# Transformer layer: gated linear and sparse attention, then gated feed-forward

A Trainium2 kernel in Tile, and a series of changes to it. Each change is traced through the code, then its result is given.

The kernel projects 256 tokens with `proj`, runs `gla_mix` and `nsa_mix` as side generators between the projection matmuls, adds the `w_out` product to the input in `h_sb`, and ends with a gated feed-forward in eleven blocks of 512. TensorE multiplies most float32 operands split into a high and a low part, three matmuls per product, and the feed-forward uses seven products instead of eight for chosen pairs of row blocks. `drive` interleaves the main generators with `urgent`, `later` and `background` work; `background` writes weight sums to DRAM through `sum_rows`. Large tiles share the 22 slots of tag `g4`, and all PSUM tiles share the 8 slots of tag `bank`. Tile derives the semaphores from tile accesses, and `tc.issue_after` adds a few ordering edges.

## The inputs

The reference program's inputs, by name, type and shape:

~~~text
x: float32 [1, 256, 2048]
attn_norm_g: float32 [1, 2048]
w_in: float32 [1, 2048, 5672]
gla_conv_w: float32 [1, 4, 2048]
gla_gate_w2: float32 [1, 16, 512]
gla_gate_b: float32 [1, 512]
gla_norm_g: float32 [1, 256]
nsa_q_norm_g: float32 [1, 128]
nsa_kc_norm_g: float32 [1, 128]
nsa_ks_norm_g: float32 [1, 128]
nsa_kw_norm_g: float32 [1, 128]
cmp_k_pos: float32 [1, 32, 128]
cmp_k_w1: float32 [1, 4096, 128]
cmp_k_w2: float32 [1, 128, 128]
cmp_v_pos: float32 [1, 32, 128]
cmp_v_w1: float32 [1, 4096, 128]
cmp_v_w2: float32 [1, 128, 128]
w_out: float32 [1, 2048, 2048]
ffn_norm_g: float32 [1, 2048]
w_gate: float32 [1, 2048, 5632]
w_up: float32 [1, 2048, 5632]
w_down: float32 [1, 5632, 2048]
~~~

## The kernel

This version passes the check below. Parts that the changes do not touch are left out, as marked.

~~~python
from contextlib import ExitStack, nullcontext
import concourse.bass as bass
import concourse.tile as tile
from concourse import mybir
from concourse._compat import with_exitstack
from concourse.masks import make_identity
F32 = mybir.dt.float32
F32R = mybir.dt.float32r
BF16 = mybir.dt.bfloat16
AF = mybir.ActivationFunctionType
ALU = mybir.AluOpType
AX = mybir.AxisListType
P = 128
S = 256
NT = S // P
D = 2048
KT = D // P
DFF = 5632
FB = 512
NFB = DFF // FB
EPS = 1e-6
NEG = -1e30
ISQ = 128.0 ** -0.5
NCMP = 15
TAU = 16.0
WARM = (3, 2, 1)
LINE = 256
LEVELS = (1, 2, 4, 8, 16, 32, 64)
MASKED = LEVELS[1:]
M_UP, M_LOW = len(MASKED), len(MASKED) + 1
C_LR, C_GO, C_NQ, C_KC, C_KS, C_KW, C_NG = 2048, 2064, 3088, 4112, 4624, 5136, 5648
# ... lines 32 to 36 left out
):
    nc = tc.nc
    act, mm = nc.scalar.activation, nc.tensor.matmul
    TT, TS, STT = nc.vector.tensor_tensor, nc.vector.tensor_scalar, nc.vector.scalar_tensor_tensor
    kp = ctx.enter_context(tc.tile_pool(name="kp", bufs=1))
    gp = ctx.enter_context(tc.tile_pool(name="gp", bufs=1))
    pp = ctx.enter_context(tc.tile_pool(name="pp", bufs=8, space=bass.MemoryType.PSUM))
    dp = ctx.enter_context(tc.tile_pool(name="dp", bufs=1, space=bass.MemoryType.DRAM))
    cp = tc.alloc_tile_pool(name="cp", bufs=1)
    s1p = tc.alloc_tile_pool(name="s1p", bufs=1)
    s2p = tc.alloc_tile_pool(name="s2p", bufs=1)
    wp = tc.alloc_tile_pool(name="wp", bufs=2)
    n_tiles = [0]
    def slot(pool, tag, bufs, align=None):
        def f(shape, dt=F32):
            n_tiles[0] += 1
            return pool.tile([P] + list(shape), dt, tag=tag, bufs=bufs, name=f"{tag}_{n_tiles[0]}", align_bytes=align)
        return f
    gx = slot(s2p, "gx", 2, LINE)
    g4, g2, g1, small = slot(gp, "g4", 22, LINE), slot(s2p, "g2", 13), slot(s1p, "g1", 7), slot(s1p, "sm", 12)
    def bank():
        n_tiles[0] += 1
        return pp.tile([P, 512], F32, tag="bank", name=f"bank_{n_tiles[0]}")
    def behind(op):
        return tc.issue_after(op.ins) if op is not None else nullcontext()
    def f32(t):
        return t.bitcast(F32)
    urgent, later, background = [], [], []
    asleep = {}
    def side():
        for task in urgent:
            asleep[task] = max(asleep.get(task, 0) - 1, 0)
        for queue in (urgent, later):
            while True:
                task = next((t for t in (urgent if queue is urgent else later[:1]) if not asleep.get(t)), None)
                if task is None:
                    break
                try:
# ... lines 75 to 78 left out
    def drain(queue):
        while queue:
            for _ in queue.pop(0):
                pass
    def drive(mains, pace):
        credit = 0.0
        for m in mains:
            for units in m:
                count[0] += units
                if background and 0 < rate[0] <= count[0]:
                    count[0] = 0
                    if next(background[0], None) is None:
                        background.pop(0)
                credit += units
                while credit >= pace:
                    side()
                    credit -= pace
    count, rate = [0], [0]
    last = {}
    def weight(tag, nk, w, bufs, dt=F32R):
        n_tiles[0] += 1
        if tag == "raw":
            t = wp.tile([P, 4 * 536], dt, tag=tag, bufs=bufs, name=f"{tag}_{n_tiles[0]}")
            return t[:, :nk * w].rearrange("p (k w) -> p k w", w=w)
        line = LINE // 4
        t = wp.tile([P, 2, 9 * line], dt, tag=tag, bufs=bufs, name=f"{tag}_{n_tiles[0]}", align_bytes=LINE)
        return t[:, :nk, :w]
    def load(src, nk, w):
        r = weight("raw", nk, w, 3, F32)
        last["dma"] = nc.sync.dma_start(r, src)
        return r
    def split(r, nk, w, k0=0, fine=False):
        res = []
        for k in range(k0, nk, 2):
            h, o = weight("hi", 2, w, 4), weight("lo", 2, w, 4)
            for i, n in ((0, 1), (1, 1)) if fine else ((0, 2),):
                act(h[:, i:i + n], r[:, k + i:k + i + n], AF.Copy)
                last["d"] = TT(o[:, i:i + n], r[:, k + i:k + i + n], f32(h[:, i:i + n]), ALU.subtract)
            res += [(h[:, 0], o[:, 0]), (h[:, 1], o[:, 1])]
        return res
    def fetch(mat, k0, nk, c0, w):
        return load(mat[k0 * P:(k0 + nk) * P, c0:c0 + w].rearrange("(k p) w -> p k w", p=P), nk, w)
    xv = x.rearrange("(t p) d -> p t d", p=P)
    NQ = 4
    def load_x(q):
        xt = g4([NT, 512])
        nc.sync.dma_start(xt, xv[:, :, q * 512:(q + 1) * 512])
        return xt
# ... lines 127 to 139 left out
    W0 = 528
    rows0, rows, rows2 = g1([P]), g1([P]), g1([P])
    w2b = cp.tile([P, 512], F32, name="w2b")
    gng = cp.tile([P, 256], F32, name="gng")
    cw2 = cp.tile([P, 2, P], F32, name="cw2")
    x_sb, first = [g4([NT, 512])], [weight("raw", 4, W0, 3, F32)]
    for c in range(2):
        k = slice(2 * c, 2 * c + 2)
# ... lines 148 to 159 left out
    x_sb += [load_x(2), load_x(3)]
    warm = g1([2, P])
    nc.vector.memset(warm, 0.0)
    act(g1([P]), warm[:, 0, :], AF.Silu)
    wb = bank()
    def warm_up(n):
        for _ in range(n):
            mm(wb[:, :256], warm[:, 0, :], warm, start=True, stop=True)
    warm_up(WARM[0])
    ident = kp.tile([P, P], F32, name="ident")
    make_identity(nc, ident)
    mhalf = kp.tile([P, 16], F32, name="mhalf")
    nc.gpsimd.memset(mhalf, -0.5)
    def transpose(o, i, n=P):
        return nc.tensor.transpose(o, i, ident[:n, :n])
    def rsqrt_(o, i):
        nc.gpsimd.tensor_tensor(o, i, mhalf[:i.shape[0], :i.shape[1]], ALU.pow)
    done = set()
    cols = kp.tile([P, 164], F32, name="cols")
# ... lines 179 to 184 left out
    kgain = cp.tile([P, 3], F32, name="kgain")
    def cols_rest():
# ... lines 187 to 199 left out
        done.add("cols")
    def flip(src, q, gcol, hi, lo, pairs=range(2), between=None):
        for pair in pairs:
            p = bank()
# ... lines 204 to 208 left out
            for group in ((0,), (1,)) if between else ((0, 1),):
# ... lines 210 to 217 left out
                if between:
                    between(group[0])
    def squares(src, q, ss):
        for t in range(NT):
            junk = g2([512])
            act(junk, src[:, t, :], AF.Square, accum_out=ss[:, t, q:q + 1])
    def rms(out, ss):
        ms = small([NT])
        nc.vector.tensor_reduce(ms, ss, AX.X, ALU.add)
        TS(ms, ms, 1.0 / D, EPS, ALU.mult, ALU.add)
        rsqrt_(out, ms)
    def chunk(banks, xh, xl, ws, first_, end, parts=((0, 512),), t_first=False, onto=False):
        order = [(k, t) for k in range(4) for t in range(NT)]
        if t_first:
# ... lines 232 to 241 left out
    first_rest = iter(())
    def proj(c0, evac, parts=((0, 512),), start=None):
        w = parts[-1][0] + parts[-1][1]
        banks = [[bank()[:, :pw] for _ in range(NT)] for _, pw in parts]
        ws = start(0) if start else None
        for q in range(NQ):
            if not start:
                ws = split(fetch(wi, 4 * q, 4, c0, w), 4, w)
            for i, u in enumerate(chunk(banks, n_h[q], n_l[q], ws, q == 0, q == 3, parts)):
                yield u
                if start and q == 0 and i == 5:
                    with behind(last["mm"]):
                        next(first_rest)
                if start and i == (12 if q == 0 else 6) and q < 3:
                    with behind(last["mm"] if q == 0 else None):
                        nxt = start(q + 1)
            if start and q < 3:
                ws = nxt
        evac(banks)
    ssx = cp.tile([P, NT, NQ], F32, name="ssx")
    rx = cp.tile([P, NT], F32, name="rx")
    rx2 = cp.tile([P, NT], F32, name="rx2")
# ... lines 264 to 266 left out
        def one(i):
            with behind(have_cols), behind(last["a"]), behind(last["d"]):
                last["a"] = act(h[:, i], r[:, i], AF.Copy)
                last["d"] = TT(o[:, i], r[:, i], f32(h[:, i]), ALU.subtract)
            res.append((h[:, i], o[:, i]))
# ... lines 272 to 312 left out
    lrT = cp.tile([P, S], F32, name="lrT")
    nc.gpsimd.memset(lrT, 1.0)
    gout = [g4([NT, 512]) for _ in range(2)]
    def ev_go(b):
        def f(banks):
            if b == 0:
                lr = small([NT, 16])
                for t in range(NT):
                    TS(lr[:, t, :], banks[0][t][:, 0:16], rx[:, t:t + 1], None, ALU.mult)
            for t in range(NT):
                at = 0
                for bk in banks:
                    src = bk[t][:, 16:] if b == 0 and at == 0 else bk[t]
                    n = src.shape[1]
                    act(gout[b][:, t, at:at + n], src, AF.Silu, scale=rx[:, t:t + 1])
                    at += n
            if b == 0:
                later.append(gla_gate(lr))
        return f
    lmask = cp.tile([P, len(MASKED) + 2, P], F32, name="lmask")
    cneg = cp.tile([P, 2, P], BF16, name="cneg")
    identb = cp.tile([P, P], BF16, name="identb")
    mneg = cp.tile([P, NT, NCMP], F32, name="mneg")
    mone = cp.tile([P, NT, NCMP], F32, name="mone")
    def affine(ap, pattern, base, cm, fill=0.0):
        nc.gpsimd.affine_select(
            out=ap, in_=ap, pattern=pattern, compare_op=ALU.is_ge, fill=fill, base=base, channel_multiplier=cm)
    def constants():
        nc.gpsimd.memset(lmask, 1.0)
        affine(lmask[:, M_UP, :], [[1, P]], -1, -1)
        affine(lmask[:, M_LOW, :], [[-1, P]], -1, 1)
        for li, l in enumerate(MASKED):
            nb = P // (2 * l)
            v = lmask[:, li, :].rearrange("p (b h i) -> p b h i", h=2, i=l)
            for half, row0 in ((1, 0), (0, l)):
                affine(v[:, :, half, :], [[-2 * l, nb], [0, l]], -row0, 1)
                affine(v[:, :, half, :], [[2 * l, nb], [0, l]], row0 + l - 1, -1)
        cnegf = g1([2, P])
        nc.gpsimd.memset(cnegf, 0.0)
        affine(cnegf, [[0, 2], [-1, P]], 0, 1, NEG)
        nc.vector.tensor_copy(cneg, cnegf)
        nc.vector.tensor_copy(identb, ident)
        nc.gpsimd.memset(mneg, 0.0)
        affine(mneg, [[P, NT], [-16, NCMP]], -31, 1, NEG)
        nc.gpsimd.memset(mone, 1.0)
        affine(mone, [[P, NT], [-16, NCMP]], -31, 1, 0.0)
# ... lines 359 to 392 left out
    v_sb = [g4([1024]) for _ in range(NT)]
    def turn_pair(src, pair):
        p = bank()
        for j in range(2):
            for t in range(NT):
                c = (2 * pair + j) * P
                transpose(p[:, j * S + t * P:j * S + (t + 1) * P], src[:, t, c:c + P])
            yield
        return p.rearrange("p (j s) -> p j s", j=2)
    def scaled(banks):
        u = g4([NT, 512])
        for t in range(NT):
            act(u[:, t, :], banks[0][t], AF.Copy, scale=rx[:, t:t + 1])
        return u
# ... lines 407 to 418 left out
    def ev_conv(ct, dst):
        def f(banks):
            urgent.append(conv(scaled(banks), ct, dst))
        return f
    def to_qk(near, far):
        def f(pair, y):
            act(near[:, pair, 0 if near is kk else 1], y[:, :, 0:P], AF.Silu)
            act(far[:, pair, 0 if far is qq else 1], y[:, :, S - 1:P - 1:-1], AF.Silu)
            done.add((near is kk, pair))
            yield
        return f
    def to_v(b):
        def f(pair, y):
            v = g2([2, S])
            act(v[:, :, 0:P], y[:, :, 0:P], AF.Silu)
            act(v[:, :, P:], y[:, :, S - 1:P - 1:-1], AF.Silu)
            done.add(("v", 2 * b + pair))
            urgent.append(turn_v(2 * b + pair, v))
            yield
        return f
    def turn_v(pair, v):
        yield 26
        p = bank()
        for t in range(NT):
            for c in range(2):
                transpose(p[:, t * S + c * P:t * S + (c + 1) * P], v[:, c, t * P:(t + 1) * P])
            yield
        for t in range(NT):
            nc.scalar.copy(v_sb[t][:, pair * 2 * P:(pair + 1) * 2 * P], p[:, t * S:(t + 1) * S])
        v_ready.add(pair)
# ... lines 449 to 453 left out
        def cut(a, l):
            return a.rearrange("p b h (n r i) -> p (b h n) r i", r=2, i=l)
        def blocks(a):
            return a.rearrange("p (b n) i -> p b n i", b=2)
# ... lines 458 to 487 left out
    def gla_scores(h, res):
# ... lines 489 to 492 left out
        todo += [(e[l][:, 0, hh], e[l][:, 1, hh]) for l in LEVELS] + [(e["off"][:, 0, hh], e["off"][:, 1, hh])]
        def pick(to, m, src):
            nc.vector.copy_predicated(to, lmask[:, m, :].bitcast(mybir.dt.uint32), src)
        for at in range(0, len(todo), 4):
# ... lines 497 to 550 left out
    def in_parts(hi, lo, ps):
        act(hi, ps, AF.Copy)
        last["d"] = TT(lo, ps, f32(hi), ALU.subtract)
    def put_mix(i, js, ts, ps):
        in_parts(m_h[i][:, js, ts], m_l[i][:, js, ts], ps)
    def gla_mix():
        res = [{} for _ in range(4)]
        while not all((i, pair) in done for i in (False, True) for pair in range(2)) or not all(("v", i) in done for i in range(4)):
            yield
        yield from gla_decay(0, GAP0)
        for _ in range(6):
            yield
        nxt = iter(())
        for h in range(4):
            if h == 1:
                nxt = gla_decay(1, GAP1)
            if h == 2:
                yield from nxt
            for _ in gla_scores(h, res[h]):
                yield
                next(nxt, None)
            if h > 1:
                while h - 2 not in v_ready:
                    yield
                yield from gla_out(h - 2, res[h - 2])
        for h in (2, 3):
            while h not in v_ready:
                yield
            for _ in range(4):
                yield
            yield from gla_out(h, res[h])
    st = {}
    def ev_kc(banks):
        urgent.append(turn_kc(scaled(banks)))
    def turn_kc(u):
        yield 20
        st["uT"] = g4([2, 2, S])
        for pair in range(2):
            ps = yield from turn_pair(u, pair)
            nc.scalar.copy(st["uT"][:, pair], ps)
        later.insert(1 if later else 0, compress())
    def ev_kv(br):
        def f(banks):
            if br == 0:
                for name, shape in (("kh", [2, 2, S]), ("kl", [2, 2, S]), ("vh", [2, NT, S]), ("vl", [2, NT, S])):
                    st[name] = g4(shape, F32R)
            if br == 1:
                gate = st["gate"] = cp.tile([P, NT, 24], F32, name="gate")
            for t in range(NT):
                keys, pv = (banks[0][t][:, :S], banks[0][t][:, S:]) if br == 0 else (banks[0][t], banks[1][t][:, :S])
                vh = st["vh"][:, br, t, :]
                act(vh, pv, AF.Copy, scale=rx[:, t:t + 1])
                STT(st["vl"][:, br, t, :], pv, rx[:, t:t + 1], f32(vh), ALU.mult, ALU.subtract)
                key_norm(br, t, keys)
                if br == 1:
                    gt = small([24])
                    TS(gt, banks[1][t][:, S:], rx[:, t:t + 1], -1.0, ALU.mult, ALU.mult)
                    TS(gt, gt, 80.0, None, ALU.min)
                    act(gt, gt, AF.Exp)
                    TS(gt, gt, 1.0, None, ALU.add)
                    nc.vector.reciprocal(gate[:, t, :], gt)
        return f
# ... lines 613 to 637 left out
    kcm = cp.tile([P, 2 * NCMP], F32, name="kcm")
    vcm = cp.tile([P, 2, P], F32R, name="vcm")
    N2 = 2 * NCMP
    G3, N3 = 32, 2 * 32 + NCMP
    def thrice(a):
        return a.unsqueeze(2).to_broadcast([P, a.shape[1], 3, NCMP])
    def groups(a):
        return a[:, :, :3 * G3].rearrange("p h (g n) -> p h g n", n=G3)[:, :, :, :NCMP]
    def compress():
        uT = st["uT"]
        def rows_of(i):
            res = []
            for j in range(2):
                to, j0 = g4([8, P]), (i % 2 * 2 + j) * 1024
                nc.gpsimd.dma_start(to, (k_w1, v_w1)[i // 2][0, j0:j0 + 1024, :].rearrange("(j p) h -> p j h", p=P))
                res.append(to)
            return res
        nxt = [rows_of(0), rows_of(1)]
        for w in range(2):
            ph = bank()
            nc.vector.memset(ph[:, :P], 0.0)
            for half in range(2):
# ... lines 660 to 667 left out
                for j in range(16):
                    g = 32 * (j % 4)
                    mm(ph[g:g + N2, :P], blk[:, j].rearrange("p h n -> p (h n)"), r[j // 8][:, j % 8, :], start=(half == 0 and j < 4),
                       stop=(half == 1 and j >= 12), tile_position=(0, g), skip_group_check=True)
                    if j % 16 == 15:
                        yield
                if w == 0:
                    nxt.append(rows_of(2 + half))
            hs = g1([P])
            nc.vector.tensor_copy(hs, ph[:, :P])
            for _ in range(10):
                yield
            pt = bank()
            transpose(pt[:, :P], hs)
            hid = g1([32])
            nc.vector.tensor_reduce(hid, pt[:, :P].rearrange("p (g m) -> p m g", g=4), AX.X, ALU.add)
            if w == 0:
                act(hid, hid, AF.Silu)
            else:
                hid3 = g2([2, P])
                nc.gpsimd.memset(hid3, 0.0)
                act(groups(hid3), thrice(hid[:, :N2].rearrange("p (h n) -> p h n", h=2)), AF.Silu)
            for _ in range(14):
                yield
            pk = bank()
            if w == 0:
                mm(pk[:N2, :P], hid[:, :N2], cw2[:, 0, :], start=True, stop=True)
                ss = small([1])
                junk = g1([P])
                act(junk[:N2], pk[:N2, :P], AF.Square, accum_out=ss[:N2])
                TS(ss[:N2], ss[:N2], 1.0 / 128, EPS, ALU.mult, ALU.add)
                rk = small([1])
                rsqrt_(rk[:N2], ss[:N2])
                kk = g1([P])
                TS(kk[:N2], pk[:N2, :P], rk[:N2], None, ALU.mult)
                for _ in range(25):
                    yield
                pt = bank()
                transpose(pt[:, :N2], kk[:N2, :], N2)
                TS(kcm, pt[:, :N2], kgain[:, 0:1], None, ALU.mult)
            else:
                for h in range(2):
                    mm(pk[:N3, h * P:(h + 1) * P], hid3[:, h, :N3], cw2[:, 1, :], start=True, stop=True)
                pv = pk[:, :S].rearrange("p (h d) -> p h d", h=2)
                act(vcm[:N3], pv[:N3], AF.Copy)
                at = slice(2 * G3, N3)
                TT(vcm[at], pv[at], f32(vcm[at]), ALU.subtract)
            yield
    nq, sc = {}, {}
    def ev_nq(kv):
        def f(banks):
            ss = small([NT, 4])
            q = g4([NT, 512])
            for t in range(NT):
                for j in range(4):
                    junk = g1([P])
                    act(junk, banks[0][t][:, j * P:(j + 1) * P], AF.Square, accum_out=ss[:, t, j:j + 1])
                nc.vector.tensor_copy(q[:, t, :], banks[0][t])
            s_ = sc[kv] = cp.tile([P, NT, 4], F32, name=f"sc{kv}")
            for t in range(NT):
                TS(s_[:, t, :], ss[:, t, :], rx2[:, t:t + 1], 1.0 / 128, ALU.mult, ALU.mult)
            TS(s_, s_, EPS, None, ALU.add)
            rsqrt_(s_.rearrange("p t h -> p (t h)"), s_.rearrange("p t h -> p (t h)"))
            for t in range(NT):
                TS(s_[:, t, :], s_[:, t, :], rx[:, t:t + 1], ISQ, ALU.mult, ALU.mult)
            urgent.append(turn_q(kv, q))
        return f
    def turn_q(kv, q):
        yield 26
        qf, qh, ql = g4([4, S]), g4([4, S], F32R), g4([4, S], F32R)
        for pair in range(2):
            js = slice(2 * pair, 2 * pair + 2)
            ps = yield from turn_pair(q, pair)
            in_parts(qh[:, js], ql[:, js], ps)
            nc.scalar.copy(qf[:, js], ps)
        nq[kv] = qf, qh, ql
    def nsa_scores(kv, t, res):
        ns, tb = (t + 1) * P, slice(t * P, (t + 1) * P)
        scv = sc[kv][:, t, :]
        qf, qh, ql = (a[:, :, tb] for a in nq[kv])
        kh, kl = (st[name][:, :, kv, :ns] for name in ("kh", "kl"))
        gv = st["gate"][:, t, 12 * kv:12 * kv + 12].rearrange("p (h b) -> p b h", b=3)
        pr = [g4([2, 2, ns]) for _ in range(2)] if t else [g4([4, 2, ns])]
        pr = [pr[j // 2][:, j % 2] if t else pr[0][:, j] for j in range(4)]
        mxs, nb, sums = small([4, 2]), small([4, 2]), small([4, 2])
        pc_ = bank()
        for j in range(4):
            p = bank()
            sv = p[:, :2 * ns].rearrange("p (b s) -> p b s", b=2)
            for i, (a, b) in enumerate(((qh, kh), (qh, kl), (ql, kh))):
                mm(sv, a[:, j], b, start=(i == 0), stop=False, skip_group_check=True)
                yield
            mm(sv[:, :, t * P:], identb, cneg, start=False, stop=True, skip_group_check=True)
            mm(pc_[:, j * NCMP:(j + 1) * NCMP], qf[:, j], kcm[:, kv * NCMP:(kv + 1) * NCMP],
               start=True, stop=True)
            yield
            nc.vector.tensor_reduce(mxs[:, j, :], sv, AX.X, ALU.max)
            TS(nb[:, j, :], mxs[:, j, :], scv[:, j:j + 1], -1.0, ALU.mult, ALU.mult)
            for b in range(2):
                act(pr[j][:, b, :], sv[:, b, :], AF.Exp, bias=nb[:, j, b:b + 1], scale=scv[:, j:j + 1],
                    accum_out=sums[:, j, b:b + 1])
        c = small([4, NCMP])
        TT(c, pc_[:, :4 * NCMP].rearrange("p (h n) -> p h n", h=4), scv.unsqueeze(2).to_broadcast([P, 4, NCMP]), ALU.mult)
        TT(c, c, mneg[:, t, :].unsqueeze(1).to_broadcast([P, 4, NCMP]), ALU.add)
        mx = small([4])
        nc.vector.tensor_reduce(mx, c, AX.X, ALU.max)
        TT(c, c, mx.unsqueeze(2).to_broadcast([P, 4, NCMP]), ALU.subtract)
        act(c, c, AF.Exp)
        sm = small([4])
        nc.vector.tensor_reduce(sm, c, AX.X, ALU.add)
        nc.vector.reciprocal(sm, sm)
        TT(sm, sm, gv[:, 0, :], ALU.mult)
        TT(c, c, mone[:, t, :].unsqueeze(1).to_broadcast([P, 4, NCMP]), ALU.mult)
        c3 = g2([4, P])
        nc.gpsimd.memset(c3, 0.0)
        TT(groups(c3), thrice(c), sm.unsqueeze(2).unsqueeze(3).to_broadcast([P, 4, 3, NCMP]), ALU.mult)
        rs = small([4, 2])
        nc.vector.reciprocal(rs, sums)
        TT(rs, rs, gv[:, 1:3, :].rearrange("p b h -> p h b"), ALU.mult)
        for j in range(4):
            for b in range(2):
                TS(pr[j][:, b, :], pr[j][:, b, :], rs[:, j, b:b + 1], None, ALU.mult)
        res.update(pr=pr, c=c3)
    def nsa_out(kv, t, res):
        pr, c, tb = res["pr"], res["c"], slice(t * P, (t + 1) * P)
        if t == 0:
            m_h[2 + kv], m_l[2 + kv] = g4([4, S], F32R), g4([4, S], F32R)
        todo = [None] + [(b, s_) for b in range(2) for s_ in range(t + 1)]
        pts = []
        def turn(i):
            pt = bank()
            n = P if i else N3
            parts = [g2([512], F32R) for _ in range(2 if i else 1)]
            for j in range(4):
                src = pr[j][:, todo[i][0], todo[i][1] * P:(todo[i][1] + 1) * P] if i else c[:, j, :N3]
                transpose(pt[:n, j * P:(j + 1) * P], src)
                if j % 2:
                    yield
            pts.append(parts)
            if i:
                in_parts(*parts, pt)
            else:
                mid, at = parts[0], slice(G3, G3 + NCMP)
                act(mid[:N3], pt[:N3], AF.Copy)
                TT(mid[at], pt[at], f32(mid[at]), ALU.subtract)
        po = bank()
        yield from turn(0)
        yield from turn(1)
        for _ in range(2):
            yield
        for i, at in enumerate(todo):
            if i + 2 < len(todo):
                yield from turn(i + 2)
            if i == 0:
                mm(po, vcm[:N3, kv, :], pts[0][0][:N3], start=True, stop=False)
                yield
                continue
            vh, vl = (st[v][:, at[0], at[1], kv * P:(kv + 1) * P] for v in ("vh", "vl"))
            for j, (v, p) in enumerate(((vh, pts[i][0]), (vh, pts[i][1]), (vl, pts[i][0]))):
                mm(po, v, p, start=False, stop=(i == len(todo) - 1 and j == 2))
                yield
        put_mix(2 + kv, slice(0, 4), tb, po.rearrange("p (j s) -> p j s", j=4))
    def nsa_mix():
        tiles = [(kv, t) for kv in range(2) for t in range(NT)]
        res = {u: {} for u in tiles}
        def ready(u):
            while u[0] not in nq or not all(("key", br, t) in done for br in range(2) for t in range(NT)):
                yield
        for i, u in enumerate(tiles):
            yield from ready(u)
            yield from nsa_scores(*u, res[u])
            if i:
                yield from nsa_out(*tiles[i - 1], res[tiles[i - 1]])
        for _ in range(2):
            yield
        yield from nsa_out(*tiles[-1], res[tiles[-1]])
    h_sb = []
    hT_h, hT_l = [], []
    ssh = kp.tile([P, NT, NQ], F32, name="ssh")
    hscale, hback = kp.tile([P, NT], F32, name="hscale"), kp.tile([P, NT], F32, name="hback")
    def w_out_half(half):
        assert all(("out", h) in done for h in range(4))
        for n in range(4):
            banks = [bank() for _ in range(NT)]
            for c in range(2):
                i = 2 * half + c
                ws = split(fetch(w_out[0], 4 * i, 4, n * 512, 512), 4, 512)
                if c == half == 0:
                    h_sb.append(load_x(n))
                yield from chunk([banks], m_h[i], m_l[i], ws, c == 0, c == 1)
            for t in range(NT):
                TT(h_sb[n][:, t, :], banks[t], h_sb[n][:, t, :], ALU.add)
            if half:
                hi, lo = g4([4, S], F32R), g4([4, S], F32R)
                hT_h.append(hi)
                hT_l.append(lo)
                urgent.append(turn_h(n, hi, lo))
    PAIRS7, FIRST7 = tuple(range(8)), {0: (0, 2, 4), 1: (0, 2, 3, 4, 5)}
    EARLY7 = (0,1,2,3,4,5)
    ALL7 = 10
    FIRST7.update({f: (0, 1, 2, 3, 4, 5, 7) for f in range(2, ALL7)})
    OLD = (1, 3)
    ORDER0, ORDER = OLD + (0, 5, 2, 4, 6, 7), (0,1,2,3,4,5,6,7)
    ORDER1 = (0,1,2,6,3,4,5,7)
    forms = {}
    turned = set()
    def pair_forms(pair, v):
        f = g2([4, P])
        a0, a1, b0, b1 = v[:, 0, :P], v[:, 0, P:], v[:, 1, :P], v[:, 1, P:]
        TT(f[:, 0], b1, a1, ALU.subtract)
        TT(f[:, 1], f[:, 0], b0, ALU.subtract)
        TT(f[:, 2], b0, b1, ALU.subtract)
        TT(f[:, 3], a0, f[:, 1], ALU.add)
        r = forms[pair] = g4([2, 4, P], F32R)
        in_parts(r[:, 0], r[:, 1], f)
    def late_forms():
        for pair in PAIRS7:
            if pair not in EARLY7:
                for _ in range(6):
                    yield
                v, ks = g2([2, S]), slice(2 * pair % 4, 2 * pair % 4 + 2)
                with behind(last["d"]):
                    TT(v, f32(hT_h[pair // 2][:, ks]), f32(hT_l[pair // 2][:, ks]), ALU.add)
                    pair_forms(pair, v)
    def turn_h(n, hi, lo):
        for _ in range(4 if n < 3 else 0):
            yield
        squares(h_sb[n], n, ssh)
        if n == 0:
            TS(hback, ssh[:, :, 0], 1.0 / 512, EPS, ALU.mult, ALU.add)
            rsqrt_(hscale, hback)
            TT(hback, hback, hscale, ALU.mult)
        hs = g4([NT, 512])
        for t in range(NT):
            act(hs[:, t, :], h_sb[n][:, t, :], AF.Copy, scale=hscale[:, t:t + 1])
        for pair in range(2):
            p = bank()
            for j in range(2):
                k = 2 * pair + j
                for t in range(NT):
                    transpose(p[:, j * S + t * P:j * S + (t + 1) * P], hs[:, t, k * P:(k + 1) * P])
                yield
            v = g2([2, S])
            for j in range(2):
                k = 2 * pair + j
                g = fg[:, 4 * n + k:4 * n + k + 1]
                act(v[:, j, :], p[:, j * S:(j + 1) * S], AF.Copy, scale=g)
            ks = slice(2 * pair, 2 * pair + 2)
            in_parts(hi[:, ks, :], lo[:, ks, :], v)
            turned.update((4 * n + 2 * pair, 4 * n + 2 * pair + 1))
            if 2 * n + pair in EARLY7:
                pair_forms(2 * n + pair, v)
    SUMS = {f: (2, 5, 7) if f >= ALL7 else (7,) for f in range(2, NFB)}
    SUMS[1] = (2, 3, 4, 5)
    SUMS[0] = (4,)
    row_sums = {}
    def sum_rows(f, pair):
        n_tiles[0] += 1
        gate, up = gx([2, 512]), gx([2, 512])
        for to, m in ((gate, w_gate), (up, w_up)):
            with behind(last["dma"]):
                nc.sync.dma_start(to, m[0][2 * pair * P:(2 * pair + 2) * P, f * FB:(f + 1) * FB].rearrange("(k p) w -> p k w", p=P))
        for _ in range(3):
            yield True
        for o, i in ((up[:, 0], up[:, 1]), (up[:, 1], gate[:, 1]), (gate[:, 1], up[:, 0]), (gate[:, 0], gate[:, 1])):
            with behind(last["d"]):
                TT(o, o, i, ALU.add)
            yield True
        to = row_sums[f, pair] = [dp.tile([P, 2, 512], F32, name=f"sums{i}_{f}_{pair}") for i in range(2)]
        for part, a in zip(to, (up, gate)):
            nc.gpsimd.dma_start(part, a)
        for _ in range(1):
            yield True
    rf = kp.tile([P, NT], F32, name="rf")
    fw = {}
    def ffn_pools():
        nonlocal g2, small
        for pool in (wp, s2p, s1p, cp):
            pool.release()
        fr = ctx.enter_context(tc.tile_pool(name="fr", bufs=1, reuse_waits="tile"))
        fs = ctx.enter_context(tc.tile_pool(name="fs", bufs=1, reuse_waits="tile"))
        fp = ctx.enter_context(tc.tile_pool(name="fp", bufs=1, reuse_waits="tile"))
        fw["sum"] = slot(fs, "fsum", 2, LINE)
        fw["raw"], fw["two"] = slot(fr, "fraw", 3, LINE), slot(fp, "ftwo", 4, LINE)
        g2, small = slot(fs, "f2", 6), slot(fs, "fm", 4)
    def load4(parts):
        r, at = fw["raw"]([4, 512]) if fw else weight("raw", 4, 512, 3, F32), 0
        for mat, k0, nk, c0 in parts:
            nc.sync.dma_start(r[:, at:at + nk], mat[k0 * P:(k0 + nk) * P, c0:c0 + 512].rearrange("(k p) w -> p k w", p=P))
            at += nk
        return r
    def two_parts():
        w = fw["two"]([2, 4, 512], F32R)
        return w[:, 0], w[:, 1]
    def parts_of(src):
        if not fw:
            return split(src, 4, 512)
        n = src.shape[1]
        hi, lo = two_parts()
        in_parts(hi[:, :n], lo[:, :n], src)
        return [(hi[:, k], lo[:, k]) for k in range(n)]
    def sums_of(r):
        s = fw["sum"]([4, 512])
        TT(s[:, 0:2], r[:, 1:3], r[:, 3:4].to_broadcast([P, 2, 512]), ALU.add)
        TT(s[:, 2], s[:, 1], r[:, 1], ALU.add)
        TT(s[:, 3], s[:, 2], r[:, 0], ALU.add)
        return s
    fetched = {}
    def fetch_sums(fb, pair):
        if (fb, pair) in row_sums:
            to = fetched[fb, pair] = fw["sum"]([4, 512])
            for i, part in enumerate(row_sums[fb, pair]):
                nc.gpsimd.dma_start(to[:, 2 * i:2 * i + 2], part)
    banks = {}
    def gate_up(fb):
        def product(q, a, w, k):
            if q not in banks:
                banks[q] = bank()
            for x, m in ((a[0], w[k][0]), (a[0], w[k][1]), (a[1], w[k][0])):
                mm(banks[q], x, m, start=todo[q] == total[q], stop=todo[q] == 1)
                todo[q] -= 1
        def tokens(k, t):
            assert k in turned
            return tuple(x[k // 4][:, k % 4, t * P:(t + 1) * P] for x in (hT_h, hT_l))
        order, sevens = (ORDER0, ORDER1, ORDER)[0 if fb == 0 else 1 if fb < ALL7 else 2], FIRST7.get(fb, PAIRS7)
        last7 = max(sevens, key=order.index)
        todo = dict.fromkeys((1, 5, 6, 7), 3 * len(sevens))
        todo.update(dict.fromkeys((2, 3, 4), 3 * len(sevens) + 6 * (8 - len(sevens))))
        todo[8] = 6 * (8 - len(sevens))
        total = dict(todo)
        if fb > 1:
            urgent.append(turn_act(fb - 1, (8, 8)))
        for at, pair in enumerate(order):
            if fb > 1 and pair not in sevens:
                drain(urgent)
            if fb == 0 and at == len(OLD):
                ffn_pools()
            a, b = 2 * pair, 2 * pair + 1
# ... lines 1006 to 1011 left out
            if pair in sevens:
# ... lines 1013 to 1018 left out
                for q in (6, 1, 5, 7, 2, 3, 4) if at == 7 else (1, 2, 3, 5, 7, 6, 4):
                    if q in of_sums and len(of_sums) == 4:
                        ws = parts_of(s4)
                        if ready:
# ... lines 1023 to 1036 left out
            if pair == last7:
                q1, u, q5u, q7u, q57u = (g2([512]) for _ in range(5))
                act(q1, banks[1], AF.Copy)
                TT(u, banks[6], q1, ALU.add)
# ... lines 1041 to 1060 left out
    def turn_act(fb, qs):
        for _ in range(2):
            yield
        gs = hidden.pop(fb)
        hi, lo = acts[fb] = g4([4, S], F32R), g4([4, S], F32R)
        for t in range(NT):
            ts = slice(t * P, (t + 1) * P)
# ... lines 1068 to 1073 left out
            in_parts(hi[:, :, ts], lo[:, :, ts], pv)
        if fb == NFB - 1:
            for pair in range(2):
                yield
                yield
                v, ks = g2([2, S]), slice(2 * pair, 2 * pair + 2)
                TT(v, f32(hi[:, ks]), f32(lo[:, ks]), ALU.add)
                pair_forms(8 + pair, v)
    DOWN = ((6, 7), (2, 3), (6, 7), (4, 8)), ((1, 6), (7, 5), (2, 3), (4, 1))
    def seed(n, qs):
        for t in range(NT):
            nc.scalar.copy(banks[qs[n][t]], h_sb[n][:, t, :])
    def down(f):
        ah, al = acts.pop(f)
        qs = DOWN[min(f, 1)]
        for n in range(4):
            bs = [banks[q] for q in qs[n]]
            ws = parts_of(load4([(w_down[0], 4 * f, 4, n * 512)]))
            if n < 3 and (f or n != 1):
                seed(n + 1, qs)
            yield from chunk([bs], ah, al, ws, False, True, onto=True)
            for t in range(NT):
                nc.scalar.copy(h_sb[n][:, t, :], bs[t])
            if n == 0 and not f:
                seed(2, qs)
    def down_last():
        f = NFB - 1
        ah, al = acts.pop(f)
        at = {q: banks[b] for q, b in ((5, 8), (7, 6), (6, 2), (2, 3), (3, 1), (1, 7), (4, 5))}
        def tokens(k, t):
            return tuple(x[:, k, t * P:(t + 1) * P] for x in (ah, al))
        def products(bk, x, w, first=False, end=False, onto=True):
            for i, (u, m) in enumerate(((x[0], w[0]), (x[0], w[1]), (x[1], w[0]))):
                mm(bk, u, m, start=(first and i == 0), stop=(end and i == 2), skip_group_check=onto)
        def plain(ws, bk, t):
            for k in range(4):
                products(bk, tokens(k, t), ws[k], end=k == 3)
                yield 2
        def put(n, t, bk):
            for c in range(0, 512, 256):
                o, v = h_sb[n][:, t, c:c + 256], bk[:, c:c + 256]
                (nc.vector.tensor_copy if c and n else nc.scalar.copy)(o, v)
                (nc.sync if c else nc.scalar).dma_start(out[t * P:(t + 1) * P, n * 512 + c:n * 512 + c + 256], o)
        def put_sum(n, t, x, y):
            o = h_sb[n][:, t, :]
            TT(o, x, y, ALU.add)
            nc.sync.dma_start(out[t * P:(t + 1) * P, n * 512:(n + 1) * 512], o)
# ... lines 1121 to 1128 left out
        for pair in range(2):
# ... lines 1130 to 1136 left out
            for q in (6, 1, 5, 7, 2, 3, 4) if pair else (2, 3, 5, 7, 6, 1, 4):
                onto = q in (2, 3, 4)
                products(at[q], *of[q], not pair and not onto, bool(pair), onto)
                yield 2
        ws = parts_of(load4([(w_down[0], 4 * f, 4, 1536)]))
        q1, u, q5u, q7u, q57u = (g2([512]) for _ in range(5))
        act(q1, at[1], AF.Copy)
        nc.scalar.copy(at[1], h_sb[3][:, 1, :])
        TT(u, at[6], q1, ALU.add)
        TT(q5u, at[5], u, ALU.subtract)
        TT(q7u, at[7], u, ALU.add)
        TT(q57u, at[5], q7u, ALU.subtract)
        put_sum(1, 0, at[2], q1)
        put_sum(2, 0, at[3], q5u)
        put_sum(1, 1, at[4], q7u)
        put_sum(2, 1, h_sb[2][:, 1, :], q57u)
        for t, bk in enumerate((banks[4], at[1])):
            yield from plain(ws, bk, t)
            put(3, t, bk)
    drive([proj(C_LR, ev_go(0), ((0, 256), (256, 272)), first_chunk)], 2)
    constants()
    background += [sum_rows(f, pair) for f in sorted(SUMS) for pair in SUMS[f]]
    rate[0] = 12
    drive([proj(C_GO + 512, ev_go(1)), proj(0, ev_conv(0, to_qk(qq, kk))), proj(512, ev_conv(4, to_qk(kk, qq))),
           proj(1024, ev_conv(8, to_v(0))), proj(1536, ev_conv(12, to_v(1)))], 1.5)
    later.append(gla_mix())
    rate[0] = 26
    drive([proj(C_KC, ev_kc), proj(C_KS, ev_kv(0)),
           proj(C_KW, ev_kv(1), ((0, 256), (256, 280))), proj(C_NQ, ev_nq(0))], 2.5)
    later.append(nsa_mix())
    rate[0] = 18
    drive([proj(C_NQ + 512, ev_nq(1))], 2.5)
    rate[0] = 14
    drive([w_out_half(0)], 2.4)
    drain(urgent)
    drain(later)
    rate[0] = 14
    drive([w_out_half(1)], 6)
    for f in range(NFB):
        if f == 1:
            later.append(late_forms())
        drive([gate_up(f)], 2 if f == 0 else 3)
        if f:
            drain(urgent)
            if f == NFB - 1:
                urgent.append(turn_act(f, (8, 8)))
            drive([down(f - 1)], 3)
    drain(urgent)
    for t, b in enumerate((7, 5)):
        nc.scalar.copy(banks[b], h_sb[0][:, t, :])
    drive([down_last()], 3)
_INS = ['x', 'attn_norm_g', 'w_in', 'gla_conv_w', 'gla_gate_w2', 'gla_gate_b', 'gla_norm_g', 'nsa_q_norm_g',
        'nsa_kc_norm_g', 'nsa_ks_norm_g', 'nsa_kw_norm_g', 'cmp_k_pos', 'cmp_k_w1', 'cmp_k_w2', 'cmp_v_pos',
        'cmp_v_w1', 'cmp_v_w2', 'w_out', 'ffn_norm_g', 'w_gate', 'w_up', 'w_down']
def kernel(**inputs):
    import numpy as _np
# ... lines 1193 to 1195 left out
    from concourse.bass_utils import run_bass_kernel_spmd as _run
    nc = _bacc.Bacc("TRN2", target_bir_lowering=False, num_devices=1)
    arrays, args = {}, []
    for name in _INS:
# ... lines 1200 to 1203 left out
        args.append(nc.dram_tensor(f"in_{name}_dram", a.shape, _mybir.dt.from_np(a.dtype), kind="ExternalInput").ap())
    args.append(nc.dram_tensor("out_0_dram", (S, D), _mybir.dt.float32, kind="ExternalOutput").ap())
# ... lines 1206 to 1210 left out
~~~

## The check

Each version is built for the chip and then run in the instruction-level simulator with its race detector on. The run must end, and the outputs must be finite and agree with the reference within bounds. A version can fail by a data race (a PSUM bank conflict among them), a semaphore race, a deadlock, NaN or inf, wrong values, a read of memory that it has not written, or a refusal by the build. The simulator fills memory that was never written with NaN and refuses most reads of bytes that still belong to an earlier tile. Tile gives a tile its slot at its first write; tiles of one tag take their slots in the order in which the code first writes them, while other ready work may be reordered; a deadlock over slots is found when the kernel is built.

## Change 1, to the kernel above

~~~diff
--- before.py
+++ after.py
@@ -53,7 +53,7 @@
             return pool.tile([P] + list(shape), dt, tag=tag, bufs=bufs, name=f"{tag}_{n_tiles[0]}", align_bytes=align)
         return f
     gx = slot(s2p, "gx", 2, LINE)
-    g4, g2, g1, small = slot(gp, "g4", 22, LINE), slot(s2p, "g2", 13), slot(s1p, "g1", 7), slot(s1p, "sm", 12)
+    g4, g2, g1, small = slot(gp, "g4", 21, LINE), slot(s2p, "g2", 13), slot(s1p, "g1", 7), slot(s1p, "sm", 12)
     def bank():
         n_tiles[0] += 1
         return pp.tile([P, 512], F32, tag="bank", name=f"bank_{n_tiles[0]}")
~~~

The change cuts the number of slots of the `g4` tag from 22 to 21 and leaves every tile that uses the tag as it was. Two things are to be checked: whether the `g4` tiles alive together in `gla_mix`, `compress` and `nsa_mix` fit 21 slots, and whether each `g4` first write in `turn_h` and `pair_forms` gets a slot whose release does not wait on that write.

The attention stages hand on `m_h` and `m_l`; `w_out_half(1)` is the last reader of entries 2 and 3, so no attention tile is left when the feed-forward blocks run. In `turn_h` and `pair_forms`, a first write that finds the tag full can wait for those four tiles. The `chunk` calls of n = 3 release them and read no other `g4` tile, so that wait does not return to itself.

The third place is `turn_act(0)`. By then `h_sb` holds 4 slots, `hT_h` and `hT_l` hold 8, and `forms` holds 8, six from `EARLY7` and two from `late_forms`. That is 20, all needed up to `gate_up(10)`. `acts[0]` needs two: `hi` takes slot 21, and `TT(lo, ps, f32(hi), ALU.subtract)` in `in_parts` has none for `lo`.

`down(0)` reads `al`, so the matmuls that take it wait. Its four weight tiles keep the 4 `ftwo` slots meanwhile. `gate_up(2)` calls `two_parts` for a fifth and waits too, so no later block runs and no `g4` slot returns: a deadlock.

Verdict: it deadlocks.

Result: the version deadlocked.

~~~text
DeadlockException: Deadlock detected!
Tile g4_873_4887 (needed by I-4902, InstTensorTensor from kernel.py::553) is waiting for a slot of tag 'g4' of pool 'gp' (bufs=21); all of that tag's slots are held by g4_537_3041, g4_592_3303, g4_634_3516, g4_676_3718, g4_709_3919, g4_710_3920, g4_724_3979, g4_733_4013, g4_734_4039, g4_735_4040, g4_749_4096, g4_758_4130, g4_759_4156, g4_760_4157, g4_774_4213, g4_783_4247, g4_784_4273, g4_785_4274, g4_844_4669, g4_850_4715, g4_872_4886.
Tile ftwo_883_5050 (needed by I-5051, InstActivation from kernel.py::552) is waiting for a slot of tag 'ftwo' of pool 'fp' (bufs=4); all of that tag's slots are held by ftwo_875_4919, ftwo_877_4954, ftwo_879_4985, ftwo_881_5018.
[cut]
~~~

## Change 2, to the kernel above

This one passes the check and is taken as given; a later change starts from it.

~~~diff
--- before.py
+++ after.py
@@ -864,7 +864,7 @@
                 urgent.append(turn_h(n, hi, lo))
     PAIRS7, FIRST7 = tuple(range(8)), {0: (0, 2, 4), 1: (0, 2, 3, 4, 5)}
     EARLY7 = (0,1,2,3,4,5)
-    ALL7 = 10
+    ALL7 = 7
     FIRST7.update({f: (0, 1, 2, 3, 4, 5, 7) for f in range(2, ALL7)})
     OLD = (1, 3)
     ORDER0, ORDER = OLD + (0, 5, 2, 4, 6, 7), (0,1,2,3,4,5,6,7)
@@ -923,7 +923,7 @@
     row_sums = {}
     def sum_rows(f, pair):
         n_tiles[0] += 1
-        gate, up = gx([2, 512]), gx([2, 512])
+        gate, up = g4([2, 512]), g4([2, 512])
         for to, m in ((gate, w_gate), (up, w_up)):
             with behind(last["dma"]):
                 nc.sync.dma_start(to, m[0][2 * pair * P:(2 * pair + 2) * P, f * FB:(f + 1) * FB].rearrange("(k p) w -> p k w", p=P))
@@ -1156,21 +1156,20 @@
     drive([proj(C_LR, ev_go(0), ((0, 256), (256, 272)), first_chunk)], 2)
     constants()
     background += [sum_rows(f, pair) for f in sorted(SUMS) for pair in SUMS[f]]
-    rate[0] = 12
+    rate[0] = 11
     drive([proj(C_GO + 512, ev_go(1)), proj(0, ev_conv(0, to_qk(qq, kk))), proj(512, ev_conv(4, to_qk(kk, qq))),
            proj(1024, ev_conv(8, to_v(0))), proj(1536, ev_conv(12, to_v(1)))], 1.5)
     later.append(gla_mix())
-    rate[0] = 26
+    rate[0] = 22
     drive([proj(C_KC, ev_kc), proj(C_KS, ev_kv(0)),
            proj(C_KW, ev_kv(1), ((0, 256), (256, 280))), proj(C_NQ, ev_nq(0))], 2.5)
     later.append(nsa_mix())
-    rate[0] = 18
+    rate[0] = 14
     drive([proj(C_NQ + 512, ev_nq(1))], 2.5)
-    rate[0] = 14
+    rate[0] = 8
     drive([w_out_half(0)], 2.4)
     drain(urgent)
     drain(later)
-    rate[0] = 14
     drive([w_out_half(1)], 6)
     for f in range(NFB):
         if f == 1:
~~~

## Change 3, on top of change 2

This one passes the check and is taken as given; a later change starts from it.

~~~diff
--- before.py
+++ after.py
@@ -897,7 +897,7 @@
             TS(hback, ssh[:, :, 0], 1.0 / 512, EPS, ALU.mult, ALU.add)
             rsqrt_(hscale, hback)
             TT(hback, hback, hscale, ALU.mult)
-        hs = g4([NT, 512])
+        hs = (gx if n < 3 else g4)([NT, 512])
         for t in range(NT):
             act(hs[:, t, :], h_sb[n][:, t, :], AF.Copy, scale=hscale[:, t:t + 1])
         for pair in range(2):
@@ -917,13 +917,13 @@
             turned.update((4 * n + 2 * pair, 4 * n + 2 * pair + 1))
             if 2 * n + pair in EARLY7:
                 pair_forms(2 * n + pair, v)
-    SUMS = {f: (2, 5, 7) if f >= ALL7 else (7,) for f in range(2, NFB)}
+    SUMS = {f: (2, 5, 7) if f > ALL7 + 1 else (2, 7) if f >= ALL7 else (7,) for f in range(2, NFB)}
     SUMS[1] = (2, 3, 4, 5)
     SUMS[0] = (4,)
     row_sums = {}
     def sum_rows(f, pair):
         n_tiles[0] += 1
-        gate, up = g4([2, 512]), g4([2, 512])
+        gate, up = gx([2, 512]), gx([2, 512])
         for to, m in ((gate, w_gate), (up, w_up)):
             with behind(last["dma"]):
                 nc.sync.dma_start(to, m[0][2 * pair * P:(2 * pair + 2) * P, f * FB:(f + 1) * FB].rearrange("(k p) w -> p k w", p=P))
~~~

## Change 4, to the kernel above

~~~diff
--- before.py
+++ after.py
@@ -53,7 +53,7 @@
             return pool.tile([P] + list(shape), dt, tag=tag, bufs=bufs, name=f"{tag}_{n_tiles[0]}", align_bytes=align)
         return f
     gx = slot(s2p, "gx", 2, LINE)
-    g4, g2, g1, small = slot(gp, "g4", 22, LINE), slot(s2p, "g2", 13), slot(s1p, "g1", 7), slot(s1p, "sm", 12)
+    g4, g2, g1, small = slot(gp, "g4", 20, LINE), slot(s2p, "g2", 13), slot(s1p, "g1", 7), slot(s1p, "sm", 12)
     def bank():
         n_tiles[0] += 1
         return pp.tile([P, 512], F32, tag="bank", name=f"bank_{n_tiles[0]}")
~~~

The change reduces the slots of the `g4` tag from 22 to 20 and alters nothing else. Two things are to be checked: whether `h_sb`, `hT_h`, `hT_l`, `forms`, `hs` and the remaining `m_h` and `m_l` tiles can share 20 slots during `w_out_half(1)` without a circular wait, and whether the `g4` tiles of `gla_mix`, `compress` and `nsa_mix` fit 20 slots.

During `w_out_half(1)` the four `m_h` and `m_l` tiles, four `h_sb`, six `hT_h` and `hT_l` tiles, six `forms` and one `hs` come to 21 if all are wanted before the `chunk` of n = 3 ends. With 20 slots one first write may have to wait, but the `chunk` calls of n = 3 read no `g4` tile other than `m_h[i]` and `m_l[i]`, so they proceed and free four. The tiles of `gla_mix`, `compress` and `nsa_mix` have no readers past `w_out_half(1)`.

What stays is fixed: 4 `h_sb`, 8 `hT_h` and `hT_l`, and 8 `forms` after the twelve yields of `late_forms` beside the 59 products of `gate_up(1)`. That fills 20 slots until `gate_up(10)`. `turn_act(0)` opens `acts[0]` with `act(hi, ps, AF.Copy)` in `in_parts`, the 21st tile.

The matmuls of `down(0)` read `ah`, so they wait for it. Four `parts_of` calls there occupy the 4 `ftwo` slots; `gate_up(2)` asks for the fifth. Blocks 2 to 10 therefore never read and release `forms` and `hT_h`, and the build finds the circle.

Verdict: it deadlocks.

Result: the version deadlocked.

~~~text
DeadlockException: Deadlock detected!
Tile g4_872_4886 (needed by I-4901, InstActivation from kernel.py::552) is waiting for a slot of tag 'g4' of pool 'gp' (bufs=20); all of that tag's slots are held by g4_537_3041, g4_592_3303, g4_634_3516, g4_676_3718, g4_709_3919, g4_710_3920, g4_724_3979, g4_733_4013, g4_734_4039, g4_735_4040, g4_749_4096, g4_758_4130, g4_759_4156, g4_760_4157, g4_774_4213, g4_783_4247, g4_784_4273, g4_785_4274, g4_844_4669, g4_850_4715.
Tile ftwo_883_5050 (needed by I-5051, InstActivation from kernel.py::552) is waiting for a slot of tag 'ftwo' of pool 'fp' (bufs=4); all of that tag's slots are held by ftwo_875_4919, ftwo_877_4954, ftwo_879_4985, ftwo_881_5018.
[cut]
~~~

## Change 5, to the kernel above

~~~diff
--- before.py
+++ after.py
@@ -1166,11 +1166,10 @@
     later.append(nsa_mix())
     rate[0] = 18
     drive([proj(C_NQ + 512, ev_nq(1))], 2.5)
-    rate[0] = 14
+    rate[0] = 8
     drive([w_out_half(0)], 2.4)
     drain(urgent)
     drain(later)
-    rate[0] = 14
     drive([w_out_half(1)], 6)
     for f in range(NFB):
         if f == 1:
~~~

The change sets `rate[0]` to 8 instead of 14 for both halves of `w_out_half`, so `background` steps of `sum_rows` are issued more often there. Two things are to be checked: whether the denser `sum_rows` steps, ordered behind `last["dma"]` and `last["d"]`, form no cycle with slot waits on `gx`, and whether `background` is empty before `ffn_pools` releases `s2p`.

`drive` advances only `background[0]`, so a `sum_rows` task issues its two stores before the next one writes `gate` and `up`. Each wait for one of the two `gx` slots therefore points at instructions issued earlier. The loads stand behind `last["dma"]`, which `load` sets, and the adds behind `last["d"]`, which `split` and `in_parts` set; `sum_rows` sets neither. Its results are read only by `fetch_sums`, into `fw["sum"]`, which exists after `ffn_pools`. So no instruction of `w_out_half` or `turn_h` has a data or slot wait on a `sum_rows` instruction, and even an add held behind an `in_parts` that lacks a `g4` slot closes no cycle.

`background` has 1 + 4 + 8 + 3 = 16 tasks of 8 yields, 9 calls each, 144 in all. `count[0]` restarts at 0 after each call, and `rate[0] <= count[0]` is met at 8 units no later than at 14. Every call thus comes at the same yield or an earlier one, and the list ends no later than in the printed kernel, which passes with the same release of `s2p`.

Verdict: it passes the check.

Result: the version passed the check.

## Change 6, on top of change 3

~~~diff
--- before.py
+++ after.py
@@ -796,15 +796,16 @@
         pts = []
         def turn(i):
             pt = bank()
-            n = P if i else N3
-            parts = [g2([512], F32R) for _ in range(2 if i else 1)]
+            at = todo[i]
+            n = P if at else N3
+            parts = [g2([512], F32R) for _ in range(2 if at else 1)]
             for j in range(4):
-                src = pr[j][:, todo[i][0], todo[i][1] * P:(todo[i][1] + 1) * P] if i else c[:, j, :N3]
+                src = pr[j][:, at[0], at[1] * P:(at[1] + 1) * P] if at else c[:, j, :N3]
                 transpose(pt[:n, j * P:(j + 1) * P], src)
                 if j % 2:
                     yield
             pts.append(parts)
-            if i:
+            if at:
                 in_parts(*parts, pt)
             else:
                 mid, at = parts[0], slice(G3, G3 + NCMP)
@@ -818,8 +819,8 @@
         for i, at in enumerate(todo):
             if i + 2 < len(todo):
                 yield from turn(i + 2)
-            if i == 0:
-                mm(po, vcm[:N3, kv, :], pts[0][0][:N3], start=True, stop=False)
+            if at is None:
+                mm(po, vcm[:N3, kv, :], pts[i][0][:N3], start=False, stop=True)
                 yield
                 continue
             vh, vl = (st[v][:, at[0], at[1], kv * P:(kv + 1) * P] for v in ("vh", "vl"))
~~~

The change makes `nsa_out` and its `turn` select the compressed branch by `todo[i]` being `None`, and gives that branch's matmul `start=False, stop=True`. Two things are to be checked: whether `turn` picks the right source, partition count and `parts` for every entry of `todo`, `(0, 0)` included, and whether the matmuls into `po`, in issue order, open and close one accumulation group.

For t = 0, `todo` is `[None, (0, 0), (1, 0)]`. A tuple with two members is true even when both are 0, so `if at` is false only for `None`. That entry gets `N3` = 79 rows, one part and the source `c`; the others get `P` rows, two parts and `pr`. The later `mid, at = parts[0], slice(G3, G3 + NCMP)` rebinds `turn`'s own `at` after its last use as an entry. This place holds.

Into `po` go 1 + 2 × 3 = 7 matmuls. The first, of the `None` entry, has `start=False, stop=True`; the other six have `start=False`. None opens the group. `po` is one of the tiles that share 8 `bank` slots, so its bank still carries an earlier tile. The Trainium skill's PSUM page states that a matmul without the first flag adds wherever earlier matmuls left the written bit set.

The first product thus accumulates onto bytes of the earlier `bank` tile, and the check refuses that data. The early `stop=True` is misplaced as well, but the missing start spoils `po` from its first matmul. A chip would produce wrong sums.

Verdict: it reads memory that it has not written, or goes out of bounds.

Result: the version read memory that it had not written, or went out of bounds.

~~~text
RuntimeError: Attempt to read data for psum tensor bank_579_3272 (id: 102) accessed memory that's potentially conflicting with
  - bank_566_3205 (line 59, id: 99)
~~~
